# Two-layer modulated transformer with windowed, block, compressed and forgetting attention

A Trainium2 kernel in Tile, and a series of changes to it. Each change is traced through the code, then its result is given.

The kernel normalises and modulates a 256-token input and runs an even attention layer, an odd attention layer and their MLPs. Projection weights stream from HBM by `SP.dma_start` into `wst` tiles and are split into high and low `F32R` parts, and TensorE multiplies them in three products per block into PSUM. ScalarE and VectorE evict the sums and do softmax, rope and most of the norms. The modulation vectors are built by generators in the deque `fill`, which `tick` and `need` advance as the projections run. Tile derives semaphore and slot waits from the order in which the code reads and writes its tiles.

## The inputs

The reference program's inputs, by name, type and shape:

~~~text
x: float32 [1, 256, 2048]
c: float32 [1, 2048]
norm_mix_g: float32 [2, 2048]
norm_mlp_g: float32 [2, 2048]
ada_w: float32 [2, 2048, 12288]
ada_b: float32 [2, 12288]
mlp_up: float32 [2, 2048, 8192]
mlp_down: float32 [2, 8192, 2048]
even_w_in: float32 [1, 2048, 4608]
even_sinks: float32 [1, 8]
even_w_out: float32 [1, 2048, 2048]
odd_w_in: float32 [1, 2048, 5664]
fox_forget_b: float32 [1, 8]
nsa_k_pos: float32 [1, 32, 128]
nsa_k_w1: float32 [1, 4096, 128]
nsa_k_w2: float32 [1, 128, 128]
nsa_v_pos: float32 [1, 32, 128]
nsa_v_w1: float32 [1, 4096, 128]
nsa_v_w2: float32 [1, 128, 128]
odd_w_out: float32 [1, 2048, 2048]
final_norm_g: float32 [2048]
~~~

## The kernel

This version passes the check below. Parts that the changes do not touch are left out, as marked.

~~~python
import math
from collections import deque
from contextlib import ExitStack, nullcontext
import numpy as np
import concourse.bacc as _bacc
import concourse.bass as bass
import concourse.tile as tile
from concourse import mybir
from concourse import mybir as _mybir
from concourse.bass_utils import run_bass_kernel_spmd
F32 = mybir.dt.float32
F32R = mybir.dt.float32r
AF = mybir.ActivationFunctionType
ALU = mybir.AluOpType
AX = mybir.AxisListType
PSUM = bass.MemoryType.PSUM
D = 2048
S = 256
KT = D // 128
HD = 128
DFF = 4 * D
SCALE = HD ** -0.5
EPS = 1e-6
NEG = -1e30
C_COS, C_SX, C_MASK, C_CMP, C_RV, C_TRI, C_ID = 0, 256, 512, 1152, 1182, 1183, 1567
C_SEL = 1695
C_TOT = 1727
C_PAD = 1760
THREE, WIDE, SWAPPED = (16, 48), (0, 0), (48, 48)
KS = 2
K2C = 2
NBIG = 32
NW = 4
NS = 8
# ... lines 35 to 37 left out
R_OUT = 1.0
R_K2 = 0.9
R_M0 = 0.6
R_ODD = 0.2
R_ODD2 = 1.0
R_M1 = 2.2
GATE = True
NORM_A = True
def _constants():
# ... lines 47 to 71 left out
    c[:, C_SEL:C_SEL + 32] = np.tile(np.eye(32, dtype=np.float32), (4, 1))
    return c
def build(tc, consts, x, c, norm_mix_g, norm_mlp_g, ada_w, ada_b, mlp_up, mlp_down, even_w_in, even_sinks,
# ... lines 75 to 77 left out
    V, A, T, G, SP = nc.vector, nc.scalar, nc.tensor, nc.gpsimd, nc.sync
    ctx = ExitStack()
    with ctx:
        def pool(name, **kw):
            return ctx.enter_context(tc.tile_pool(name=name, **kw))
# ... lines 83 to 95 left out
        cst = opnd.tile([128, C_PAD], F32, name="cst")
        cos, sx = cst[:, C_COS:C_COS + S], cst[:, C_SX:C_SX + S]
        mask = cst[:, C_MASK:C_MASK + 640]
        ident = cst[:, C_ID:C_ID + 128]
        ones = cst[:, C_TRI + 128:C_TRI + 256]
        xT = opnd.tile([128, KT, S], F32, name="xT")
        xs = opnd.tile([128, KT, 2 * S], F32R, name="xs")
        colA = const.tile([128, 80], F32, name="colA")
        adab = const.tile([128, 192], F32, name="adab")
        mod = const.tile([128, 12, KT], F32, name="mod")
        cond = const.tile([128, KT], F32, name="cond")
        sinkb = const.tile([128, 8], F32, name="sinkb")
        sacc = const.tile([128, S], F32, name="sacc")
        Rs = sacc
        def aux(shape=(128, 512)):
            return psx.tile(list(shape), F32, tag="aux", name="aux")
        def bank():
            return psa.tile([128, 512], F32, tag="bank", name="bank")
        def t256(shape=(128, S)):
            return tmp.tile(list(shape), F32, tag="t", name="t")
        def pair():
            return tmp.tile([128, 2, S], F32, tag="t2", name="t2", bufs=2)
        def u_tile():
            return big.tile([128, 2, S], F32, tag="b", name="u")
        def s32(shape=(128, 32)):
            return sml.tile(list(shape), F32, tag="s", name="s", bufs=5)
        last = []
        gate = {}
        power = const.tile([128, 2], F32, name="power")
        V.memset(power, -0.5)
        def square_add(kt, first):
            if first:
                A.activation(sacc, xT[:, kt, :], AF.Square)
            else:
                s = t256()
                i = A.activation(s, xT[:, kt, :], AF.Square)
                if kt >= KT - 2:
                    last.append(s)
                    gate.update(A=i.ins)
                else:
                    V.tensor_tensor(sacc, sacc, s, op=ALU.add)
        crow = big.tile([16, 128], F32, tag="b", name="crow")
        rows = big.tile([96, 3, 128], F32, tag="b", name="rows")
        A.dma_start(crow, c.rearrange("o (k p) -> (o k) p", p=128))
        SP.dma_start(cst[:, C_ID:C_TOT], consts[:, C_ID:C_TOT])
        A.dma_start(rows[0:32, 0, :], norm_mix_g.rearrange("l (k p) -> (l k) p", p=128))
        A.dma_start(rows[32:64, 0, :], norm_mlp_g.rearrange("l (k p) -> (l k) p", p=128))
# ... lines 143 to 145 left out
        xtok = [[wst.tile([128, 1024], F32, tag="w", name="xtok") for _ in range(2)] for _ in range(2)]
        for q in range(2):
            for j in range(2):
                SP.dma_start(xtok[q][j], x[0, 128 * j:128 * j + 128, 1024 * q:1024 * q + 1024])
        ps = aux()
        T.transpose(ps[:, 0:16], crow, ident[0:16, 0:16])
        th = s32()
        A.activation(th[:, 0:KT], ps[:, 0:16], AF.Tanh, scale=0.5)
        V.tensor_scalar(th[:, 0:KT], th[:, 0:KT], 1.0, 0.5, op0=ALU.add, op1=ALU.mult)
        V.tensor_tensor(cond, th[:, 0:KT], ps[:, 0:16], op=ALU.mult)
        ssq = s32()
        for q in range(2):
            for j in range(2):
                junk = wrk.tile([128, 1024], F32, tag="acc", name="junk")
                A.activation(junk, xtok[q][j], AF.Square, accum_out=ssq[:, 2 * j + q:2 * j + q + 1])
            for h in range(4):
                ps = psm.tile([128, 2, S], F32, tag="mm", name="xps")
                k0 = 8 * q + 2 * h
                for kk in range(2):
                    for j in range(2):
                        T.transpose(ps[:, kk, 128 * j:128 * j + 128], xtok[q][j][:, 128 * (2 * h + kk):128 * (2 * h + kk) + 128], ident)
                V.tensor_copy(xT[:, k0:k0 + 2, :], ps)
        ss0 = s32()
        V.tensor_reduce(ss0[:, 0:2], ssq[:, 0:4].rearrange("p (j q) -> p j q", q=2), AX.X, ALU.add)
        def late_vectors():
            ps = aux()
            T.transpose(ps[:, 0:80], rows[0:80, 0, :], ident[0:80, 0:80])
            V.tensor_copy(colA, ps[:, 0:80])
            for l in range(2):
                ps = aux()
                T.transpose(ps[:, 0:96], rows[:, 1 + l, :], ident[0:96, 0:96])
                V.tensor_copy(adab[:, 96 * l:96 * l + 96], ps[:, 0:96])
        fb = const.tile([128, 8], F32, name="fb")
        def later_vectors():
            SP.dma_start(cst[:, 0:C_ID], consts[:, 0:C_ID])
            srow = att.tile([1, 8], F32, tag="srow", name="srow")
            SP.dma_start(srow, even_sinks)
            frow = att.tile([1, 8], F32, tag="frow", name="frow")
            SP.dma_start(frow, fox_forget_b)
            return srow, frow
        def sinks(srow, frow):
            for row, dst in ((srow, sinkb), (frow, fb)):
                ps = aux()
                T.matmul(ps[:, 0:8], ones[0:1, :], row, start=True, stop=True)
                V.tensor_copy(dst, ps[:, 0:8])
        def after(e):
            return tc.issue_after(gate[e]) if e in gate else nullcontext()
        def ada(l, secs, c0, cw, tensor):
            cols = cw * len(secs)
            split = len(secs) == 2 and cw == 256
            kn = KS * 512 // (cw if split else cols)
            if tensor:
                row = psx.tile([128, 512], F32, tag="row", name="row")
            else:
                acc = wrk.tile([128, 1024], F32, tag="acc", name="acc")[:, 0:cols]
            for t in range(KT // kn):
                src = ada_w[l, 128 * kn * t:128 * kn * (t + 1), :].rearrange("(k p) (s n) -> p k s n", p=128, n=D)
                for z, s in enumerate(secs if split else secs[0:1]):
                    w = wst.tile([128, kn, cw if split else cols], F32, tag="w", name="wa")
                    if kn == 1:
                        SP.dma_start(w[:, 0, :].rearrange("p (s n) -> p s n", n=cw), src[:, 0, secs[0]:secs[-1] + 1, c0:c0 + cw])
                    else:
                        SP.dma_start(w, src[:, :, s, c0:c0 + cw])
                    if l == 1:
                        def add(t=t, w=w):
                            with tc.issue_after(wl_last[0]):
                                if t == 0:
                                    V.tensor_scalar(acc, w[:, 0, :], cond[:, 0:1], None, op0=ALU.mult)
                                else:
                                    V.scalar_tensor_tensor(acc, w[:, 0, :], cond[:, t:t + 1], acc, op0=ALU.mult, op1=ALU.add)
                            if t == KT - 1:
                                columns(l, secs, c0, cw, tensor, acc)
                        behind.append(((l, secs[0]), add))
                        continue
                    for i in range(kn):
                        k = kn * t + i
                        hold = after("V")
                        if tensor:
                            q, n = 32 * (k % 4), cw if split else cols
                            T.matmul(row[q:q + 32, n * z:n * z + n], cond[:, k:k + 1].to_broadcast([128, 32]), w[:, i, :],
                                     start=k < 4 and z == 0, stop=k >= KT - 4 and (not split or z == 1), tile_position=(0, q), skip_group_check=True)
                        elif k == 0:
                            with hold:
                                V.tensor_scalar(acc, w[:, i, :], cond[:, 0:1], None, op0=ALU.mult)
                        else:
                            with hold:
                                V.scalar_tensor_tensor(acc, w[:, i, :], cond[:, k:k + 1], acc, op0=ALU.mult, op1=ALU.add)
                if t == KT // kn - 1 and l == 0:
                    if tensor:
                        acc = wrk.tile([128, 1024], F32, tag="acc", name="acc")[:, 0:512]
                        A.activation(acc, row, AF.Copy)
                    columns(l, secs, c0, cw, tensor, acc)
                yield t == KT // kn - 1
        late = deque()
        behind = deque()
        wl_last = [None]
        def columns(l, secs, c0, cw, tensor, acc):
            red = s32()
            blocks = cw * len(secs) // 512
            def block(b):
                ps = psx.tile([128, 4, 128], F32, tag=("aux", "row")[b], name="cps")
                for i in range(4):
                    T.transpose(ps[:, i, :], acc[:, 512 * b + 128 * i:512 * b + 128 * i + 128], ident)
                src = ps.rearrange("p a (j q) -> p a j q", q=32)[:, :, :, 0] if tensor else ps
                V.tensor_reduce(red[:, 4 * b:4 * b + 4], src, AX.X, ALU.add)
                if b < blocks - 1:
                    return
                k0, n = c0 // 128, cw // 128
                for z, s in enumerate(secs):
                    m = mod[:, 6 * l + s, k0:k0 + n]
                    a0 = 96 * l + 16 * s + k0
                    V.tensor_tensor(m, red[:, n * z:n * z + n], adab[:, a0:a0 + n], op=ALU.add)
                    if s in (1, 4):
                        g0 = (0 if s == 1 else 32) + 16 * l + k0
                        V.scalar_tensor_tensor(m, m, 1.0, colA[:, g0:g0 + n], op0=ALU.add, op1=ALU.mult)
            for b in range(blocks):
                late.append(((l, secs[0]), lambda b=b: block(b)))
        fill = deque()
        credit = [0.0]
        rate = [0.0]
        def queue(l, secs, tensor, c0, cw):
            fill.append(((l, secs[0]), ada(l, secs, c0, cw, tensor)))
        def pump():
            while fill:
                if next(fill[0][1]):
                    fill.popleft()
                return
        def tick():
            if late:
                late.popleft()[1]()
            for _ in range(len(behind)):
                behind.popleft()[1]()
            credit[0] += 2 * rate[0]
            while credit[0] >= 1.0:
                credit[0] -= 1.0
                pump()
        def need(left, *keys):
            while sum(k in keys for k, _ in fill) > left:
                pump()
            while any(k in keys for k, _ in behind):
                behind.popleft()[1]()
            while any(k in keys for k, _ in late):
                late.popleft()[1]()
        def part(pool, tag, at):
            t = pool.tile([128, KS * 512 + 64], F32R, tag=tag, name=tag)
            return t[:, at:at + KS * 512].rearrange("p (k n) -> p k n", k=KS)
        def load(W, r0, kn, c0, ncol, place=THREE):
            parts = []
            for g in range(0, kn, KS):
                w = wst.tile([128, KS, ncol], F32, tag="w", name="w")
                SP.dma_start(w, W[r0 + 128 * g:r0 + 128 * (g + KS), c0:c0 + ncol].rearrange("(k p) n -> p k n", p=128))
                wh, wl = part(whp, "wh", place[0]), part(wlp, "wl", place[1])
                with after("A"):
# ... lines 299 to 304 left out
        def mm_tile():
            return psm.tile([128, 512], F32, tag="mm", name="mm")
        def mm_T(P, ws, c0, m, rhs, first, last):
            for k, (wh, wl) in enumerate(ws):
                f, e = first and k == 0, last and k == len(ws) - 1
                hi, lo = rhs[k][:, 0:S], rhs[k][:, S:2 * S]
                for i, (st, mv) in enumerate(((wh, hi), (wh, lo), (wl, hi))):
                    T.matmul(P[0:m, 0:S], st[:, c0:c0 + m], mv, start=f and i == 0, stop=e and i == 2)
        def mm_V(Ps, ws, c0, n, k0, first, last):
            for j in range(2):
                for k, (wh, wl) in enumerate(ws):
                    f, e = first and k == 0, last and k == len(ws) - 1
                    hi = xs[:, k0 + k, 128 * j:128 * j + 128]
                    lo = xs[:, k0 + k, S + 128 * j:S + 128 * j + 128]
                    T.matmul(Ps[j][:, 0:n], hi, wh[:, c0:c0 + n], start=f, stop=False)
                    T.matmul(Ps[j][:, 0:n], hi, wl[:, c0:c0 + n], start=False, stop=False)
                    T.matmul(Ps[j][:, 0:n], lo, wh[:, c0:c0 + n], start=False, stop=e)
        def xs_rhs(k0, n=4):
            return [xs[:, k0 + k, :] for k in range(n)]
        def proj(W, c0, outs):
            Ps = []
            off = 0
            for kind, n, ev in outs:
                Ps.append((off, [mm_tile() for _ in range(n // 128 if kind == "T" else 2)]))
                off += n
            fresh = len(hgen) == 4
            for g in range(4):
                ws = load(W, 512 * g, 4, c0, off, WIDE if outs[0][0] == "V" else THREE)
                if hgen:
                    ia, iv = hgen.popleft()()
                    if g == 0 and GATE:
                        gate.update(A=ia.ins, V=iv.ins)
                tick()
                if fresh and g == 0:
                    hi, lo = xs[:, 0, 0:S], xs[:, 0, S:2 * S]
                    for i, (z, mv) in enumerate(((0, hi), (1, hi), (0, lo))):
                        for mt in range(4):
                            T.matmul(Ps[0][1][mt][:, 0:S], ws[0][z][:, 128 * mt:128 * mt + 128], mv, start=i == 0, stop=False)
                    for k in range(1, 4):
                        for mt in range(4):
                            mm_T(Ps[0][1][mt], ws[k:k + 1], 128 * mt, 128, xs_rhs(k, 1), False, False)
                    continue
                for (kind, n, ev), (o, P) in zip(outs, Ps):
                    if kind == "T":
                        for mt in range(n // 128):
                            mm_T(P[mt], ws, o + 128 * mt, 128, xs_rhs(4 * g), g == 0, g == 3)
                            if g == 3:
                                ev(mt, P[mt])
                    else:
                        mm_V(P, ws, o, n, 4 * g, g == 0, g == 3)
                        if g == 3:
                            for j in range(2):
                                ev(j, P[j])
            gate.clear()
        def kproj(W, g, c0, outs, k0=None, kn=4, held=None, end=False, fresh=False):
            k0 = 4 * g if k0 is None else k0
            ws = load(W, 128 * k0, kn, c0, 512, THREE if outs[0][1] == "T" else SWAPPED)
            tick()
            Ps = held or [mm_tile() for _ in outs]
            seeded = g > 0 and not held
            flat = [dst.rearrange("p a b -> p (a b)") for _, _, dst in outs]
            if seeded:
                for i, P in enumerate(Ps):
                    A.activation(P, flat[i], AF.Copy)
            if fresh:
                hi, lo = xs[:, k0, 0:S], xs[:, k0, S:2 * S]
                for e, (z, mv) in enumerate(((0, hi), (1, hi), (0, lo))):
                    for i, (o, _, _) in enumerate(outs):
                        for h in range(2):
                            c = o + 128 * h
                            T.matmul(Ps[i][:, 256 * h:256 * h + 256], ws[0][z][:, c:c + 128], mv, start=h == 0 and e == 0, stop=False, skip_group_check=True)
            for k, (wh, wl) in enumerate(ws):
                if fresh and k == 0:
                    continue
                for i, (o, kind, _) in enumerate(outs):
                    for h in range(2):
                        if kind == "T":
                            hi, lo = xs[:, k0 + k, 0:S], xs[:, k0 + k, S:2 * S]
                            c = o + 128 * h
                            tri3 = ((wh[:, c:c + 128], hi), (wh[:, c:c + 128], lo), (wl[:, c:c + 128], hi))
                        else:
                            j, n, c = (h, 256, o) if kind == "V2" else (kind, 256, o + 256 * h)
                            hi = xs[:, k0 + k, 128 * j:128 * j + 128]
                            lo = xs[:, k0 + k, S + 128 * j:S + 128 * j + 128]
                            tri3 = ((hi, wh[:, c:c + n]), (hi, wl[:, c:c + n]), (lo, wh[:, c:c + n]))
                        first = h == 0 and k == 0 and not seeded and not (held and g)
                        last = h == 1 and k == kn - 1 and (end or not held)
                        for e, (st, mv) in enumerate(tri3):
                            T.matmul(Ps[i][:, 256 * h:256 * h + 256], st, mv, start=first and e == 0, stop=last and e == 2, skip_group_check=True)
                if k == kn - 1 and (end or not held):
                    for i, P in enumerate(Ps):
                        A.activation(flat[i], P, AF.Copy)
        def evict(P, dst, n=128):
            A.activation(dst, P[0:n, 0:S], AF.Copy)
        def rope(dst, u):
            t2 = pair()
            sxb, cosb = sx.unsqueeze(1).to_broadcast([128, 2, S]), cos.unsqueeze(1).to_broadcast([128, 2, S])
            A.activation(t2[0:64], u[64:128], AF.Copy)
            A.activation(t2[64:128], u[0:64], AF.Copy)
            V.tensor_tensor(t2, t2, sxb, op=ALU.mult)
            V.tensor_tensor(u, u, cosb, op=ALU.mult)
            V.tensor_tensor(dst, u, t2, op=ALU.add)
        def split_to(dst, src):
            A.activation(dst[:, 0:S], src, AF.Copy)
            V.tensor_tensor(dst[:, S:2 * S], src, dst[:, 0:S].bitcast(F32), op=ALU.subtract)
        def hs_early(n):
            ts = [hs_tile() for _ in range(n)]
            for t in ts:
                G.memset(t[:, 0:1].bitcast(F32), 0.0)
            return ts
        def hs_tile():
            return big.tile([128, 2 * S], F32R, tag="b", name="hs")
        def st32():
            return att.tile([128, 32], F32, tag="st", name="st", bufs=4)
        def rstd(ms):
            v, r = s32(), s32()
            V.tensor_scalar(v[:, 0:2], ms, 1.0 / D, EPS, op0=ALU.mult, op1=ALU.add)
            G.tensor_tensor(r[:, 0:2], v[:, 0:2], power, op=ALU.pow)
            return r
# ... lines 424 to 431 left out
        def norm_scale(ms, hold=False):
# ... lines 433 to 436 left out
            R = aux()
# ... lines 438 to 440 left out
            return R[:, 0:S]
        def make_h(l, sh, sc, R, ks=range(KT)):
            done = []
            for k in ks:
# ... lines 445 to 453 left out
        def lazy_h(l, sh, sc, R):
            for g in range(4):
                hgen.append(lambda g=g: make_h(l, sh, sc, Rs if g else R, range(4 * g, 4 * g + 4)))
        ot = []
        def residual(l, s, sq, final=False):
            def ev(mt, P, blk):
                kt = 4 * blk + mt
# ... lines 461 to 475 left out
        def hst_out():
            return [[u_tile().rearrange("p a c -> p (a c)") for _ in range(4)] for _ in range(2)]
        def down(W, row0, tiles, order, ev, lazy=None, sums=True, mid=None):
            for blk in range(4):
                P = [mm_tile() for _ in range(4)]
# ... lines 481 to 493 left out
        def hidden(tiles, u):
            h = hs_tile()
            split_to(h, u)
            tiles.append(h)
# ... lines 498 to 510 left out
        def squared(p):
            A.activation(p, p, AF.Relu)
            A.activation(p, p, AF.Square)
# ... lines 514 to 540 left out
        def p_tile():
            return att.tile([128, 416], F32, tag="p", name="p", bufs=3)
        def scores(q, k, k0=0):
            sc = bank()
            T.matmul(sc[:, 0:128], q[:, 0:128], k[:, k0:k0 + 128], start=True, stop=True)
            T.matmul(sc[:, 128:384], q[:, 128:256], k[:, k0:k0 + 256], start=True, stop=True)
            return sc
        def smax(p, sc, m, segs):
            for i, (o, n, mk, scl, init) in enumerate(segs):
                V.tensor_tensor_reduce(p[:, o:o + n], sc[:, o:o + n], mk, scl, init, ALU.add, ALU.max, m[:, i:i + 1])
        def spexp(p, m, den, segs):
            for i, (o, n) in enumerate(segs):
                A.activation(p[:, o:o + n], p[:, o:o + n], AF.Exp, bias=m[:, i:i + 1], accum_out=den[:, i:i + 1])
        def pT(p, pt):
            for b in range(3):
                T.transpose(pt[:, 128 * b:128 * b + 128], p[:, 128 * b:128 * b + 128], ident)
            s = att.tile([128, 384], F32, tag="pt", name="pt", bufs=2)
            A.activation(s, pt[:, 0:384], AF.Copy)
            return s
        def causal_head(h, q, k, v, mk0, mk1, scl=SCALE, sink=None):
# ... lines 561 to 565 left out
            spexp(p, st[:, 2:4], st[:, 4:6], [(0, 128), (128, 256)])
            if sink is not None:
                for i in range(2):
                    A.activation(st[:, 8 + i:9 + i], sink, AF.Exp, bias=st[:, 2 + i:3 + i])
# ... lines 570 to 577 left out
            o = sc
            T.matmul(o[:, 0:256], v[0], pt[:, 0:256], start=True, stop=False)
            T.matmul(o[:, 128:256], v[1], pt[:, 256:384], start=False, stop=True)
            split_to(h, o[:, 0:256])
        def copy_v(dst):
            def ev(j, P):
                n = dst.shape[2]
                A.activation(dst[:, j, :], P[:, 0:n], AF.Copy)
            return ev
        def even():
            W = even_w_in[0]
# ... lines 589 to 592 left out
            for b in range(2):
                for z in (qa, ka, va):
                    z.append([u_tile() for _ in range(2)])
            def swa(b):
                for i in range(4):
                    h = 4 * b + i
                    v = [vb[:, j, 128 * b:128 * b + 128] for j in range(2)]
                    o[8 + h] = hs_tile()
                    causal_head(o[8 + h], qb[b][i // 2][:, i % 2, :], kb[:, b, :], v, mask[:, 0:128], mask[:, 384:640],
                                           sink=sinkb[:, h:h + 1])
# ... lines 603 to 608 left out
            held = [bank() for _ in range(2)]
            end = len(K1_GROUPS) - 1
            def features(g):
                need(end - g, (0, 0))
                k0, kn = K1_GROUPS[g]
                return make_h(0, 0, 1, Rs, range(k0, k0 + kn))
            for g, (k0, kn) in enumerate(K1_GROUPS):
                features(g)
                rate[0] = R_K1[g]
                if g == end:
                    srow = later_vectors()
                kproj(W, g, 4096, [(0, "T", kb), (256, "V2", vb)], k0, kn, held, g == end)
                if g == end:
                    rope(kb, kb)
                for b in range(2):
                    kproj(W, g, 3072 + 512 * b, [(256 * i, "T", qb[b][i]) for i in range(2)], k0, kn)
                    if g == end:
                        if b == 0:
                            sinks(*srow)
                        for i in range(2):
                            rope(qb[b][i], qb[b][i])
                        swa(b)
                for b in range(2):
                    kproj(W, g, 512 * b, [(256 * i, "T", qa[b][i]) for i in range(2)], k0, kn)
                    kproj(W, g, 1024 + 512 * b, [(256 * i, "T", ka[b][i]) for i in range(2)], k0, kn)
                    if g == end:
                        for i in range(2):
                            rope(qa[b][i], qa[b][i])
                            rope(ka[b][i], ka[b][i])
                    kproj(W, g, 2048 + 512 * b, [(0, j, va[b][j]) for j in range(2)], k0, kn)
                    if g == end:
                        moba(b)
            return o
        def up_streamed(l, R):
            us = [u_tile() for _ in range(8 * K2C)]
            for g in range(4):
                need(3 - g, (l, 3))
                ia, iv = make_h(l, 3, 4, Rs if g else R, range(4 * g, 4 * g + 4))
                for b in range(4 * K2C):
                    if g == 0 and b == 2 and GATE:
                        gate.update(A=ia.ins, V=iv.ins)
                    kproj(mlp_up[l], g, 512 * b, [(256 * i, "T", us[2 * b + i]) for i in range(2)], fresh=g == 0 and b == 0)
                gate.clear()
            return us
        def compress_in(a, pos):
            prow = att.tile([32, 128], F32, tag="prow", name="prow")
            SP.dma_start(prow, pos)
            ps = aux()
            T.transpose(ps[:, 0:32], prow, ident[0:32, 0:32])
            pc = s32()
            V.tensor_copy(pc, ps[:, 0:32])
            av = a.rearrange("p h (b l) -> p l h b", l=16)
            X = [u_tile().rearrange("p a c -> p (a c)").rearrange("p (l m) -> p l m", m=32) for _ in range(2)]
            for half in range(2):
                V.memset(X[half][:, :, 30:32], 0.0)
                V.tensor_tensor(X[half][:, :, 0:30].rearrange("p l (h n) -> p l h n", n=15), av[:, :, :, half:half + 15],
                                pc[:, 16 * half:16 * half + 16].unsqueeze(2).unsqueeze(3).to_broadcast([128, 16, 2, 15]), op=ALU.add)
            return X
        def compress(X, w1, w2):
            w2s = att.tile([128, 128], F32, tag="w2", name="w2", bufs=2)
            SP.dma_start(w2s, w2)
            y = bank()
            for half in range(2):
                ws = []
                for z in range(2):
                    ws.append(wst.tile([128, 8, 128], F32, tag="w", name="w1"))
                    r0 = 2048 * half + 1024 * z
                    SP.dma_start(ws[z], w1[r0:r0 + 1024, :].rearrange("(l p) m -> p l m", p=128))
                for l in range(16):
                    j, ll = l % 4, 16 * half + l
                    T.matmul(y[32 * j:32 * j + 32, 0:128], X[half][:, l, :], ws[l // 8][:, l % 8, :], start=ll < 4, stop=ll >= 28, tile_position=(0, 32 * j))
            return y, w2s
        def gelu_sum(y):
            ys = t256()
            V.tensor_copy(ys[:, 0:128], y[:, 0:128])
            ps = aux()
            T.matmul(ps[:, 0:32], ys[:, 0:128], cst[:, C_SEL:C_SEL + 32], start=True, stop=True)
            z, q = s32(), s32()
            V.tensor_copy(z, ps[:, 0:32])
# ... lines 688 to 692 left out
            gt = att.tile([128, 32], F32, tag="gt", name="gt", bufs=2)
            V.tensor_scalar(gt, q, 0.5, None, op0=ALU.mult)
            return gt
        def odd():
            W = odd_w_in[0]
            o = [None] * 16
            tri = cst[:, C_TRI:C_TRI + 384]
            kc, vc, vs, vw, kw = [u_tile() for _ in range(5)]
            kx = att.tile([128, 2, 15 + S], F32, tag="kx", name="kx")
            def to_pair(dst):
                return lambda mt, P: evict(P, dst[mt // 2][:, mt % 2, :])
            proj(W, 4104, [("T", 512, to_pair([kc, vc]))])
            rope(kc, kc)
            ft = const.tile([128, 2, 32], F32, name="ft")
            gate = const.tile([128, 2, 24], F32, name="gate")
            lf = const.tile([128, 2, 8], F32, name="lf")
            cum = const.tile([128, 2, 8], F32, name="cum")
            def window_and_gates():
                Pk = [mm_tile() for _ in range(2)]
                Pv = [mm_tile() for _ in range(2)]
                for g in range(4):
                    w = wst.tile([128, 4, 256], F32, tag="w", name="w")
                    SP.dma_start(w, W[512 * g:512 * g + 512, 5128:5384].rearrange("(k p) n -> p k n", p=128))
                    wh, wl = [q.rearrange("p k n -> p (k n)").rearrange("p (k n) -> p k n", n=256) for q in (part(whp, "wh", THREE[0]), part(wlp, "wl", THREE[1]))]
                    A.activation(wh, w, AF.Copy)
                    V.tensor_tensor(wl, w, wh.bitcast(F32), op=ALU.subtract)
                    tick()
                    for mt in range(2):
                        mm_T(Pk[mt], [(wh[:, k, :], wl[:, k, :]) for k in range(4)], 128 * mt, 128, xs_rhs(4 * g), g == 0, g == 3)
                        if g == 3:
                            evict(Pk[mt], kw[:, mt, :])
                    ws = []
                    for h in range(2):
                        r0 = 512 * g + 256 * h
                        w = wst.tile([128, 2, 288], F32, tag="w", name="wg")
                        SP.dma_start(w[:, :, 0:280], W[r0:r0 + 256, 5384:5664].rearrange("(k p) n -> p k n", p=128))
                        SP.dma_start(w[:, :, 280:288], W[r0:r0 + 256, 3072:3080].rearrange("(k p) n -> p k n", p=128))
                        wh, wl = [q.rearrange("p k n -> p (k n)")[:, 0:640].rearrange("p (k n) -> p k n", n=320)[:, :, 0:288]
                                  for q in (part(whp, "wh", SWAPPED[0]), part(wlp, "wl", SWAPPED[1]))]
                        A.activation(wh, w, AF.Copy)
                        V.tensor_tensor(wl, w, wh.bitcast(F32), op=ALU.subtract)
                        ws.extend((wh[:, k, :], wl[:, k, :]) for k in range(2))
                    mm_V(Pv, ws, 0, 288, 4 * g, g == 0, g == 3)
                    if g == 3:
                        for j in range(2):
                            A.activation(ft[:, j, :], Pv[j][:, 256:288], AF.Copy)
                            A.activation(vw[:, j, :], Pv[j][:, 0:256], AF.Copy)
            def gates():
                A.activation(gate, ft[:, :, 0:24], AF.Tanh, scale=0.5)
                V.tensor_scalar(gate, gate, 1.0, 0.5, op0=ALU.add, op1=ALU.mult)
                la, lz = const.tile([128, 2, 8], F32, name="la"), const.tile([128, 2, 8], F32, name="lz")
                lq = const.tile([128, 2, 8], F32, name="lq")
                z = ft[:, :, 24:32]
                V.tensor_tensor(z, z, fb.unsqueeze(1).to_broadcast([128, 2, 8]), op=ALU.add)
                A.activation(la, z, AF.Abs)
                A.activation(la, la, AF.Exp, scale=-1.0)
# ... lines 749 to 755 left out
                    V.tensor_scalar(lq, lq, 1.0 / n, None, op0=ALU.add)
                V.scalar_tensor_tensor(lz, lz, 2.0, lq, op0=ALU.mult, op1=ALU.mult)
                V.scalar_tensor_tensor(lf, z, 0.0, lz, op0=ALU.min, op1=ALU.subtract)
            def cumulate():
                ps = aux()
                T.matmul(ps[:, 0:8], tri[:, 0:128], lf[:, 0, :], start=True, stop=True)
                T.matmul(ps[:, 8:16], tri[:, 128:256], lf[:, 0, :], start=True, stop=False)
                T.matmul(ps[:, 8:16], tri[:, 256:384], lf[:, 1, :], start=False, stop=True)
                V.tensor_copy(cum, ps[:, 0:16].rearrange("p (j h) -> p j h", h=8))
            proj(W, 4616, [("T", 256, lambda mt, P: evict(P, kx[:, mt, 15:15 + S])), ("V", 256, copy_v(vs))])
            rope(kx[:, :, 15:15 + S], kx[:, :, 15:15 + S])
            Xk, Xv = compress_in(kc, nsa_k_pos[0]), compress_in(vc, nsa_v_pos[0])
            window_and_gates()
            rope(kw, kw)
            gates()
            yk, w2k = compress(Xk, nsa_k_w1[0], nsa_k_w2[0])
            qd = [[u_tile() for _ in range(2)] for _ in range(2)]
            proj(W, 3080, [("T", 512, to_pair(qd[0]))])
            for i in range(2):
# ... lines 775 to 782 left out
            vcm = const.tile([15, 2, 128], F32, name="vcm")
            ps = aux()
            T.matmul(ps[:, 0:30], w2k, gk[:, 0:30], start=True, stop=True)
            V.tensor_copy(kx[:, :, 0:15], ps[:, 0:30].rearrange("p (h n) -> p h n", n=15))
            ps = aux((128, 2, 256))
            for h in range(2):
                T.matmul(ps[0:15, h, 0:128], gv[:, 15 * h:15 * h + 15], w2v, start=True, stop=True)
            V.tensor_copy(vcm, ps[0:15, :, 0:128])
            rate[0] = R_ODD2
            rv = cst[:, C_RV:C_RV + 1]
            cmk = cst[:, C_CMP:C_CMP + 30]
            def nsa_head(hh, q, h):
                kv = h // 4
                sa = bank()
                T.matmul(sa[:, 0:143], q[:, 0:128], kx[:, kv, 0:143], start=True, stop=True)
                T.matmul(sa[:, 143:414], q[:, 128:256], kx[:, kv, 0:271], start=True, stop=True)
                sb = scores(q, kw[:, kv, :])
                pa, pb, st = p_tile(), p_tile(), st32()
                sega = [(0, 15, cmk[:, 0:15], SCALE, NEG), (143, 15, cmk[:, 15:30], SCALE, NEG),
                        (15, 128, mask[:, 0:128], SCALE, NEG), (158, 256, mask[:, 128:384], SCALE, NEG)]
                segb = [(0, 128, mask[:, 0:128], SCALE, NEG), (128, 256, mask[:, 128:384], SCALE, NEG)]
                smax(pa, sa, st[:, 0:4], sega)
                smax(pb, sb, st[:, 4:6], segb)
                V.tensor_scalar(st[:, 8:14], st[:, 0:6], -1.0, None, op0=ALU.mult)
                spexp(pa, st[:, 8:12], st[:, 16:20], [s[:2] for s in sega])
                spexp(pb, st[:, 12:14], st[:, 20:22], [s[:2] for s in segb])
                V.reciprocal(st[:, 24:30], st[:, 16:22])
                V.tensor_tensor(st[:, 24:30].rearrange("p (b j) -> p b j", j=2), st[:, 24:30].rearrange("p (b j) -> p b j", j=2),
                                gate[:, :, 3 * h:3 * h + 3].rearrange("p j b -> p b j"), op=ALU.mult)
                V.tensor_tensor(st[:, 24:25], st[:, 24:25], rv, op=ALU.mult)
                for i, s in enumerate(sega):
                    V.tensor_scalar(pa[:, s[0]:s[0] + s[1]], pa[:, s[0]:s[0] + s[1]], st[:, 24 + i:25 + i], None, op0=ALU.mult)
                for i, s in enumerate(segb):
                    V.tensor_scalar(pb[:, s[0]:s[0] + s[1]], pb[:, s[0]:s[0] + s[1]], st[:, 28 + i:29 + i], None, op0=ALU.mult)
                pt, ov = sa, sa
                for b, o0 in enumerate((15, 158, 286)):
                    T.transpose(pt[:, 128 * b:128 * b + 128], pa[:, o0:o0 + 128], ident)
                T.transpose(pt[0:15, 384:512], pa[:, 0:15], ident)
                for b in range(3):
                    T.transpose(sb[:, 128 * b:128 * b + 128], pb[:, 128 * b:128 * b + 128], ident)
                T.transpose(sb[0:15, 384:512], pa[:, 143:158], ident)
                pas, pbs = [att.tile([128, 384], F32, tag="pt", name="pt", bufs=2) for _ in range(2)]
                pcs = att.tile([15, 256], F32, tag="pc", name="pc")
                A.activation(pas, pt[:, 0:384], AF.Copy)
                A.activation(pcs[:, 0:128], pt[0:15, 384:512], AF.Copy)
                A.activation(pbs, sb[:, 0:384], AF.Copy)
                A.activation(pcs[:, 128:256], sb[0:15, 384:512], AF.Copy)
                T.matmul(ov[:, 0:256], vcm[:, kv, :], pcs, start=True, stop=False)
                T.matmul(ov[:, 0:256], vs[:, 0, 128 * kv:128 * kv + 128], pas[:, 0:256], start=False, stop=False)
                T.matmul(ov[:, 0:256], vw[:, 0, 128 * kv:128 * kv + 128], pbs[:, 0:256], start=False, stop=False)
                T.matmul(ov[:, 128:256], vs[:, 1, 128 * kv:128 * kv + 128], pas[:, 256:384], start=False, stop=False)
                T.matmul(ov[:, 128:256], vw[:, 1, 128 * kv:128 * kv + 128], pbs[:, 256:384], start=False, stop=True)
                split_to(hh, ov[:, 0:256])
            o[8:16] = hs_early(8)
            for h in range(8):
                nsa_head(o[8 + h], qd[h // 4][h % 4 // 2][:, h % 2, :], h)
            def fox_bias(h):
                nb = t256()
                for j in range(2):
                    V.tensor_scalar(nb[:, 128 * j:128 * j + 128], ones, lf[:, j, h:h + 1], -1.0, op0=ALU.mult, op1=ALU.mult)
                ps = aux()
                T.matmul(ps[:, 0:256], nb[:, 0:128], tri[:, 0:256], start=True, stop=False)
                T.matmul(ps[:, 128:256], nb[:, 128:256], tri[:, 256:384], start=False, stop=True)
                mh = att.tile([128, 384], F32, tag="mh", name="mh", bufs=1)
                V.scalar_tensor_tensor(mh[:, 0:128], ps[:, 0:128], cum[:, 0, h:h + 1], mask[:, 0:128], op0=ALU.add, op1=ALU.add)
                V.scalar_tensor_tensor(mh[:, 128:384], ps[:, 0:256], cum[:, 1, h:h + 1], mask[:, 128:384], op0=ALU.add, op1=ALU.add)
                return mh
            for b in range(2):
                q = [u_tile() for _ in range(2)]
                proj(W, 512 * b, [("T", 512, to_pair(q))])
                for i in range(2):
                    V.tensor_scalar(q[i], q[i], SCALE, None, op0=ALU.mult)
# ... lines 855 to 864 left out
        norm_scale(ss0[:, 0:2])
        for (k0, kn), tensor in zip(K1_GROUPS, K1_T):
            queue(0, (0, 1), tensor, 128 * k0, 128 * kn)
        late_vectors()
        queue(0, (2,), True, 0, 512)
# ... lines 870 to 872 left out
        for g in range(4):
            queue(0, (3, 4), False, 512 * g, 512)
        for c0 in (0, 1024):
            queue(0, (5,), False, c0, 1024)
        for i, sec in enumerate((1, 0, 2, 4, 3, 5)):
            for c0 in (0, 1024):
                queue(1, (sec,), False, c0, 1024)
        o = even()
        rate[0] = R_OUT
        down(even_w_out[0], 0, o, (2, 3, 0, 1), residual(0, 2, True), (0, 2))
        R = norm_scale(sumsq(), True)
# ... lines 884 to 898 left out
        for b in range(4):
            for j in range(2):
                V.tensor_scalar(ot[j][b], ot[j][b], r[:, j:j + 1], None, op0=ALU.mult)
                SP.dma_start(out[0, 128 * j:128 * j + 128, 512 * b:512 * b + 512], ot[j][b])
_INS = ["x", "c", "norm_mix_g", "norm_mlp_g", "ada_w", "ada_b", "mlp_up", "mlp_down", "even_w_in", "even_sinks",
        "even_w_out", "odd_w_in", "fox_forget_b", "nsa_k_pos", "nsa_k_w1", "nsa_k_w2", "nsa_v_pos", "nsa_v_w1",
        "nsa_v_w2", "odd_w_out", "final_norm_g"]
_OUTS = [((1, S, D), "float32")]
def kernel(**inputs):
    nc = _bacc.Bacc("TRN2", target_bir_lowering=False, num_devices=1, dynamic_dma_scratch_size=1024)
    arrays = {"in_consts_dram": _constants()}
    for n in _INS:
        arrays[f"in_{n}_dram"] = np.ascontiguousarray(inputs[n])
    args = []
    for name, a in arrays.items():
        args.append(nc.dram_tensor(name, a.shape, _mybir.dt.from_np(a.dtype), kind="ExternalInput").ap())
    for i, (shape, dt) in enumerate(_OUTS):
        args.append(nc.dram_tensor(f"out_{i}_dram", shape, _mybir.dt.from_np(np.dtype(dt)), kind="ExternalOutput").ap())
# ... lines 917 to 921 left out
~~~

## The check

Each version is built for the chip and then run in the instruction-level simulator with its race detector on. The run must end, and the outputs must be finite and agree with the reference within bounds. A version can fail by a data race (a PSUM bank conflict among them), a semaphore race, a deadlock, NaN or inf, wrong values, a read of memory that it has not written, or a refusal by the build. The simulator fills memory that was never written with NaN and refuses most reads of bytes that still belong to an earlier tile. Tile gives a tile its slot at its first write; tiles of one tag take their slots in the order in which the code first writes them, while other ready work may be reordered; a deadlock over slots is found when the kernel is built.

## Change 1, to the kernel above

~~~diff
--- before.py
+++ after.py
@@ -176,8 +176,9 @@
                 T.transpose(ps[:, 0:96], rows[:, 1 + l, :], ident[0:96, 0:96])
                 V.tensor_copy(adab[:, 96 * l:96 * l + 96], ps[:, 0:96])
         fb = const.tile([128, 8], F32, name="fb")
+        def tables():
+            SP.dma_start(cst[:, 0:C_ID], consts[:, 0:C_ID])
         def later_vectors():
-            SP.dma_start(cst[:, 0:C_ID], consts[:, 0:C_ID])
             srow = att.tile([1, 8], F32, tag="srow", name="srow")
             SP.dma_start(srow, even_sinks)
             frow = att.tile([1, 8], F32, tag="frow", name="frow")
@@ -265,8 +266,9 @@
         rate = [0.0]
         def queue(l, secs, tensor, c0, cw):
             fill.append(((l, secs[0]), ada(l, secs, c0, cw, tensor)))
+        closed = [(0, 2)]
         def pump():
-            while fill:
+            while fill and fill[0][0] not in closed:
                 if next(fill[0][1]):
                     fill.popleft()
                 return
@@ -615,16 +617,19 @@
             for g, (k0, kn) in enumerate(K1_GROUPS):
                 features(g)
                 rate[0] = R_K1[g]
+                if g == end - 1:
+                    srow = later_vectors()
                 if g == end:
-                    srow = later_vectors()
+                    closed.clear()
+                    tables()
                 kproj(W, g, 4096, [(0, "T", kb), (256, "V2", vb)], k0, kn, held, g == end)
                 if g == end:
                     rope(kb, kb)
                 for b in range(2):
                     kproj(W, g, 3072 + 512 * b, [(256 * i, "T", qb[b][i]) for i in range(2)], k0, kn)
+                    if g == end - 1 and b == 0:
+                        sinks(*srow)
                     if g == end:
-                        if b == 0:
-                            sinks(*srow)
                         for i in range(2):
                             rope(qb[b][i], qb[b][i])
                         swa(b)
~~~

The load of `cst[:, 0:C_ID]` moves into `tables()`, called in the last group, while `later_vectors` and `sinks` move one group earlier and `closed` stops `pump` at key `(0, 2)` until then. Two things are to be checked: whether every loop in `need` still ends while `closed` is set, and whether every column of `cst` that `sinks` reads through `ones` is written before that read.

`queue` appends the `(0, 0)` entries of `K1_GROUPS` to `fill` before the first `(0, 2)` entry, and `pump` only advances `fill[0]`. `features(g)` calls `need(end - g, (0, 0))`, which pumps only while more than `end - g` such entries remain. While one remains it is at the head, and `(0, 0)` is not in `closed`, so every pump advances. The loop ends in each group, also in the last, where it runs before `closed.clear()`. `tick` lowers `credit[0]` before each pump and ends too.

`ones` is `cst[:, C_TRI + 128:C_TRI + 256]`, columns 1311 to 1438. The first load fills `cst[:, C_ID:C_TOT]`, from column 1567 up; the only printed write of the lower columns is `tables()`, at `g == end`. `sinks(*srow)` is traced at `g == end - 1`, so its matmul takes `ones[0:1, :]` with no write in front of it.

Tile sees a read followed by a write and makes the load wait for the matmul. That read of `cst` therefore finds unfilled columns, and on a chip `sinkb` and `fb` would come from bytes that the kernel had not written.

Verdict: it reads memory that it has not written, or goes out of bounds.

Result: the version read memory that it had not written, or went out of bounds.

~~~text
RuntimeError: Attempt to read data for sbuf tensor cst_94 (id: 6) accessed memory that's uninitialized
~~~

## Change 2, to the kernel above

~~~diff
--- before.py
+++ after.py
@@ -707,6 +707,7 @@
             gate = const.tile([128, 2, 24], F32, name="gate")
             lf = const.tile([128, 2, 8], F32, name="lf")
             cum = const.tile([128, 2, 8], F32, name="cum")
+            ncum = const.tile([128, 2, 8], F32, name="ncum")
             def window_and_gates():
                 Pk = [mm_tile() for _ in range(2)]
                 Pv = [mm_tile() for _ in range(2)]
@@ -762,6 +763,7 @@
                 T.matmul(ps[:, 8:16], tri[:, 128:256], lf[:, 0, :], start=True, stop=False)
                 T.matmul(ps[:, 8:16], tri[:, 256:384], lf[:, 1, :], start=False, stop=True)
                 V.tensor_copy(cum, ps[:, 0:16].rearrange("p (j h) -> p j h", h=8))
+                V.tensor_scalar(ncum, cum, -1.0, None, op0=ALU.mult)
             proj(W, 4616, [("T", 256, lambda mt, P: evict(P, kx[:, mt, 15:15 + S])), ("V", 256, copy_v(vs))])
             rope(kx[:, :, 15:15 + S], kx[:, :, 15:15 + S])
             Xk, Xv = compress_in(kc, nsa_k_pos[0]), compress_in(vc, nsa_v_pos[0])
@@ -837,12 +839,9 @@
             for h in range(8):
                 nsa_head(o[8 + h], qd[h // 4][h % 4 // 2][:, h % 2, :], h)
             def fox_bias(h):
-                nb = t256()
+                ps = aux()
                 for j in range(2):
-                    V.tensor_scalar(nb[:, 128 * j:128 * j + 128], ones, lf[:, j, h:h + 1], -1.0, op0=ALU.mult, op1=ALU.mult)
-                ps = aux()
-                T.matmul(ps[:, 0:256], nb[:, 0:128], tri[:, 0:256], start=True, stop=False)
-                T.matmul(ps[:, 128:256], nb[:, 128:256], tri[:, 256:384], start=False, stop=True)
+                    T.transpose(ps[:, 128 * j:128 * j + 128], ncum[:, j, h:h + 1].to_broadcast([128, 128]), ident)
                 mh = att.tile([128, 384], F32, tag="mh", name="mh", bufs=1)
                 V.scalar_tensor_tensor(mh[:, 0:128], ps[:, 0:128], cum[:, 0, h:h + 1], mask[:, 0:128], op0=ALU.add, op1=ALU.add)
                 V.scalar_tensor_tensor(mh[:, 128:384], ps[:, 0:256], cum[:, 1, h:h + 1], mask[:, 128:384], op0=ALU.add, op1=ALU.add)
~~~

`fox_bias` now fills `ps` by transposing a broadcast column of `ncum`, the negated `cum`, in place of building `nb` and multiplying it by `tri`. Two things are to be checked: whether each transpose puts in every row of `ps` the negated running sums that the matmuls gave, and whether the second transpose into `ps` leaves the first one's columns intact.

`cumulate` forms `cum` for j = 0 from `tri[:, 0:128]` and `lf[:, 0, :]`, and for j = 1 from `tri[:, 128:256]` with `lf[:, 0, :]` plus `tri[:, 256:384]` with `lf[:, 1, :]`. The removed matmuls used the same three blocks of `tri` against `nb`, which repeated the negated `lf` column 128 times. Every row of `ps` thus held minus `cum[t, j, h]` at column 128j + t. `ncum` is written directly after `cum` in the same function. A transpose yields in.T @ identity, and partition t of the broadcast input holds `ncum[t, j, h]` in all 128 columns. Every output row therefore holds that value at column 128j + t, as before.

The outputs `ps[:, 0:128]` and `ps[:, 128:256]` are disjoint, 1,024 bytes of one 2 KiB bank. The Trainium skill, page "PSUM — Partial Sum Buffer", states that a start flag clears status bits and no data, and that transposes packed in one bank are safe because nothing accumulates. The first block survives, and `mh` reads only columns 0 to 255, all written.

Verdict: it passes the check.

Result: the version passed the check.

## Change 3, to the kernel above

~~~diff
--- before.py
+++ after.py
@@ -176,17 +176,20 @@
                 T.transpose(ps[:, 0:96], rows[:, 1 + l, :], ident[0:96, 0:96])
                 V.tensor_copy(adab[:, 96 * l:96 * l + 96], ps[:, 0:96])
         fb = const.tile([128, 8], F32, name="fb")
+        def tables():
+            SP.dma_start(cst[:, 0:C_ID], consts[:, 0:C_ID])
         def later_vectors():
-            SP.dma_start(cst[:, 0:C_ID], consts[:, 0:C_ID])
             srow = att.tile([1, 8], F32, tag="srow", name="srow")
             SP.dma_start(srow, even_sinks)
             frow = att.tile([1, 8], F32, tag="frow", name="frow")
             SP.dma_start(frow, fox_forget_b)
             return srow, frow
+        unit = const.tile([1, 128], F32, name="unit")
+        V.memset(unit, 1.0)
         def sinks(srow, frow):
             for row, dst in ((srow, sinkb), (frow, fb)):
                 ps = aux()
-                T.matmul(ps[:, 0:8], ones[0:1, :], row, start=True, stop=True)
+                T.matmul(ps[:, 0:8], unit, row, start=True, stop=True)
                 V.tensor_copy(dst, ps[:, 0:8])
         def after(e):
             return tc.issue_after(gate[e]) if e in gate else nullcontext()
@@ -265,8 +268,9 @@
         rate = [0.0]
         def queue(l, secs, tensor, c0, cw):
             fill.append(((l, secs[0]), ada(l, secs, c0, cw, tensor)))
+        closed = [(0, 2)]
         def pump():
-            while fill:
+            while fill and fill[0][0] not in closed:
                 if next(fill[0][1]):
                     fill.popleft()
                 return
@@ -615,16 +619,19 @@
             for g, (k0, kn) in enumerate(K1_GROUPS):
                 features(g)
                 rate[0] = R_K1[g]
+                if g == end - 1:
+                    srow = later_vectors()
                 if g == end:
-                    srow = later_vectors()
+                    closed.clear()
+                    tables()
                 kproj(W, g, 4096, [(0, "T", kb), (256, "V2", vb)], k0, kn, held, g == end)
                 if g == end:
                     rope(kb, kb)
                 for b in range(2):
                     kproj(W, g, 3072 + 512 * b, [(256 * i, "T", qb[b][i]) for i in range(2)], k0, kn)
+                    if g == end - 1 and b == 0:
+                        sinks(*srow)
                     if g == end:
-                        if b == 0:
-                            sinks(*srow)
                         for i in range(2):
                             rope(qb[b][i], qb[b][i])
                         swa(b)
~~~

The load of `cst[:, 0:C_ID]` moves into `tables()` in the last group, `later_vectors` and `sinks` run one group earlier with a memset row `unit`, and `closed` holds `pump` at `(0, 2)`. Two things are to be checked: whether everything `sinks` reads is written before the earlier call, and whether no `need` call waits on work behind the closed key before `closed.clear()`.

`V.memset(unit, 1.0)` stands before `sinks` is defined and fills all 128 columns of the one-partition tile, the same shape as the `ones[0:1, :]` it replaces. `later_vectors` loads `srow` and `frow` at the top of group `end - 1`, and `sinks(*srow)` follows in that group after two `kproj` calls. Both matmuls read only `unit` and a `row`, so Tile has a write to order before each read. `tables()` stands before the first `kproj` of the last group, where `later_vectors` made the same load, so `rope` and `swa` still find `cos`, `sx` and `mask` loaded.

Before `closed.clear()`, the printed lines of `even` call `need` only through `features`, with the key `(0, 0)`. Those entries were queued ahead of every `(0, 2)` entry, and `pump` serves `fill[0]`, so while any is counted the head is open and advances. A closed head idles only the pumps of `tick`, whose loop lowers `credit[0]` first and ends. The `need` for `(l, 3)` in `up_streamed` belongs to the MLP, after `even` has cleared the list.

Verdict: it passes the check.

Result: the version passed the check.

## Change 4, to the kernel above

~~~diff
--- before.py
+++ after.py
@@ -186,7 +186,7 @@
         def sinks(srow, frow):
             for row, dst in ((srow, sinkb), (frow, fb)):
                 ps = aux()
-                T.matmul(ps[:, 0:8], ones[0:1, :], row, start=True, stop=True)
+                T.matmul(ps[:, 0:8], ident[0:1, 0:1].to_broadcast([1, 128]), row, start=True, stop=True)
                 V.tensor_copy(dst, ps[:, 0:8])
         def after(e):
             return tc.issue_after(gate[e]) if e in gate else nullcontext()
@@ -198,6 +198,7 @@
                 row = psx.tile([128, 512], F32, tag="row", name="row")
             else:
                 acc = wrk.tile([128, 1024], F32, tag="acc", name="acc")[:, 0:cols]
+            pairs = []
             for t in range(KT // kn):
                 src = ada_w[l, 128 * kn * t:128 * kn * (t + 1), :].rearrange("(k p) (s n) -> p k s n", p=128, n=D)
                 for z, s in enumerate(secs if split else secs[0:1]):
@@ -216,6 +217,17 @@
                             if t == KT - 1:
                                 columns(l, secs, c0, cw, tensor, acc)
                         behind.append(((l, secs[0]), add))
+                        continue
+                    if tensor and not split:
+                        pairs.append((t, w))
+                        if t % 2:
+                            for tt, ww in pairs:
+                                for i in range(kn):
+                                    k = kn * tt + i
+                                    q = 32 * (k % 4)
+                                    T.matmul(row[q:q + 32, 0:cols], cond[:, k:k + 1].to_broadcast([128, 32]), ww[:, i, :],
+                                             start=k < 4, stop=k >= KT - 4, tile_position=(0, q), skip_group_check=True)
+                            pairs.clear()
                         continue
                     for i in range(kn):
                         k = kn * t + i
~~~

`sinks` takes its ones from a broadcast `ident[0:1, 0:1]`, and the unsplit tensor path of `ada` collects two `w` tiles in `pairs` before issuing their matmuls. Two things are to be checked: whether `ident[0:1, 0:1]` holds 1.0 when `sinks` reads it, and whether a `wst` slot held across a `yield` is always freed without needing a slot that waits on it.

`ident` is `cst[:, C_ID:C_ID + 128]`, and `SP.dma_start(cst[:, C_ID:C_TOT], consts[:, C_ID:C_TOT])` loads it at the start, ahead of every transpose. `T.transpose(ps[:, 0:16], crow, ident[0:16, 0:16])` uses it as an identity, so element (0, 0) is 1.0. Its broadcast to `[1, 128]` gives the row of ones that spreads `row` over 128 partitions.

The printed unsplit tensor call `queue(0, (2,), True, 0, 512)` has `cols` = 512 and `kn` = 2, hence eight steps. An even step stores one `w`, and the next odd step issues the four matmuls of both tiles. `pump` advances only `fill[0]`, so at most one such slot is held across a `yield`. The two matmuls that free it read their own `ww` and `cond` and write `row`. None reads the partner or a later `wst` tile, and ready work may be reordered, so no slot wait closes a circle.

Step 7 is odd and empties `pairs` before `A.activation(acc, row, AF.Copy)`. All sixteen k are summed, with `start` on k 0 to 3, one in each 32-partition quadrant.

Verdict: it passes the check.

Result: the version passed the check.

## Change 5, on top of change 3

~~~diff
--- before.py
+++ after.py
@@ -629,9 +629,9 @@
                     rope(kb, kb)
                 for b in range(2):
                     kproj(W, g, 3072 + 512 * b, [(256 * i, "T", qb[b][i]) for i in range(2)], k0, kn)
-                    if g == end - 1 and b == 0:
-                        sinks(*srow)
                     if g == end:
+                        if b == 0:
+                            sinks(*srow)
                         for i in range(2):
                             rope(qb[b][i], qb[b][i])
                         swa(b)
~~~

The call of `sinks` returns to the last group, after the first `qb` projection, while `later_vectors` still loads `srow` and `frow` one group earlier. Two things are to be checked: whether the `srow` and `frow` tiles keep their `att` slots and data until `sinks` reads them, and whether `sinkb` and `fb` are written before `swa` and the later gates read them.

`later_vectors` is called once, at `g == end - 1`, and makes one `att` tile of tag `srow` and one of tag `frow`. No other printed tile carries either tag, and in this kernel, which places no tile with `offset=`, slots are shared only within a tag, so nothing takes these slots while the last group starts. After its DMA neither tile is written again. Its one reader is `T.matmul(ps[:, 0:8], unit, row, start=True, stop=True)`, which Tile orders behind the DMA, and the release of the tile follows that read. `unit` was set to 1.0 by a memset traced earlier still.

In the last group with `b == 0`, `sinks(*srow)` stands before the ropes of `qb[0]` and before `swa(0)`. `V.tensor_copy(dst, ps[:, 0:8])` fills all eight columns of `sinkb` there, so heads 0 to 3 in `swa(0)` and 4 to 7 in `swa(1)` read `sinkb[:, h:h+1]` after that write. The same call fills `fb`, whose printed reader is `gates`, inside `odd`. Every read has its write in front of it.

Verdict: it passes the check.

Result: the version passed the check.
